# A change to a kernel

A Trainium2 kernel in raw Bass. Each change is traced through the code before it is run; then its result is given, and at the end why.

## The inputs

From the reference program:

~~~python
D_MODEL = 1024
BATCH = 1
SEQ = 256
DEPTH = 2
N_HEADS = 8
N_KV_HEADS = 2
HEAD_DIM = 64
Q_PER_KV = N_HEADS // N_KV_HEADS
ATTN_WIDTH = N_HEADS * HEAD_DIM
KV_WIDTH = N_KV_HEADS * HEAD_DIM
N_BRANCH = 3
CMP_LEN = 32
CMP_STRIDE = 16
CMP_HIDDEN = 128
SEL_LEN = 64
SEL_TOPK = 16
N_LOCAL_SEL = 2
WINDOW = 512
Q_BLOCK = 64
CONV_WIDTH = D_MODEL // 2
CONV_KERNEL = 31
MIX_WIDTH = ATTN_WIDTH + CONV_WIDTH
IN_WIDTH = ATTN_WIDTH + 6 * KV_WIDTH + N_HEADS * N_BRANCH + 2 * CONV_WIDTH
ROPE_THETA = 500000.0
ROPE_DIM = HEAD_DIM // 4
D_FF = 7 * D_MODEL // 2
N_EXPERTS = 8
TOP_K = 2
MOE_BLOCK = 128
EPS = 1e-6
GRID_W = 64
A_Q_HEADS = 8
A_KV_HEADS = 2
A_GROUP = A_Q_HEADS // A_KV_HEADS
B_HEADS = 4
B_V_DIM = 2 * HEAD_DIM
A_WIDTH = A_Q_HEADS * HEAD_DIM
B_WIDTH = B_HEADS * B_V_DIM
A_Q_COLS = A_Q_HEADS * HEAD_DIM
A_KV_COLS = A_KV_HEADS * HEAD_DIM
B_QK_COLS = 2 * B_HEADS * HEAD_DIM
B_V_COLS = B_HEADS * B_V_DIM
N_BRANCH_2 = 2
D_FF_2 = 2816
Q_BLOCK_2 = 128
N_ADA = 9
def setup_inputs(seed=0):
    out = dict(first_inputs(seed))
    for name, value in second_inputs(seed + 1).items():
        if name != "x":
            out[name + "_2"] = value
    return out
def setup_inputs(seed=0):
    import zlib
    import numpy as np
    out = dict(_drawn_inputs(seed))
    spreads = {}
    factors = {'q_norm_g': 5.51,
     'k_norm_g': 4.051,
     'cmp_pos_k': 7.368,
     'conv_ln_b': 3.064,
     'ada_b_2': 6.824,
     'norm_g_2': 8.0,
     'qk_g_2': 8.0,
     'lam_p_2': 4.784,
     'subln_g_2': 41.829,
     'b_gate_2': 52.912,
     'final_g_2': 8.274}
    for name, (base, spread) in spreads.items():
        noise = np.random.default_rng([zlib.crc32(name.encode()), seed]).standard_normal(out[name].shape)
        drawn = base * np.exp(spread * noise) if base else spread * noise
        out[name] = jnp.asarray(drawn.astype(out[name].dtype))
    for name, factor in factors.items():
        out[name] = (out[name] * factor).astype(out[name].dtype)
    return out
~~~

## The kernel

This version passes the check below. Parts that the changes do not touch are left out, as marked.

~~~python
import itertools
from contextlib import ExitStack
import numpy as np
import concourse.bass as bass
from concourse import mybir
ALU = mybir.AluOpType
ACT = mybir.ActivationFunctionType
F32 = mybir.dt.float32
I32 = mybir.dt.int32
U32 = mybir.dt.uint32
AX = mybir.AxisListType.X
MUL, ADD, SUB, MAX, MIN = ALU.mult, ALU.add, ALU.subtract, ALU.max, ALU.min
EQ = ALU.is_equal
P = 128
D = 1024
S = 256
NS = 4
EPS = 1e-6
# ... lines 19 to 22 left out
NCMP = 15
TWO_PI = 6.283185307179586
MAGIC = 12582912.0
CI, CO, CC, CM, CV, CF, CD, CA, CT, CR = np.cumsum([0, 128, 128, 128, 30, 2, 8, 512, 256, 128]).tolist()
# ... lines 27 to 29 left out
STAGES = ("mix1", "ffn1", "mix1", "moe", "ffn2", "mix2", "ffn2", "ffn2", "mix2", "ffn2")
# ... lines 31 to 57 left out
        self.sem = sem
# ... lines 59 to 65 left out
        self.sem, self.n = sem, 0
    def up(self):
        self.n += 1
        return self.sem, 1
    def last(self):
        return self.sem, self.n
class Ring:
    def __init__(self, tile, sems):
        self.tile, self.sems = tile, sems
        self.order, self.place, self.landed, self.given = [], {}, {}, {}
        self.filled = [0] * NS
    def plan(self, key, given, parts=1):
# ... lines 78 to 81 left out
        self.landed[key] = (self.sems[i % NS], self.filled[i % NS])
# ... lines 83 to 88 left out
    def view(self, key, c, n, at=0):
        return self.tile[:, self.place[key] % NS, at:at + c * n].rearrange("p (c n) -> p c n", c=c)
# ... lines 91 to 96 left out
def build(nc, A, out):
    with ExitStack() as ctx:
# ... lines 99 to 102 left out
        def signal(name, **per):
            return Signal(sem(name), **per)
        PS = ctx.enter_context(nc.psum_tensor("PS", [P, 8, 512], F32))
        ring = sb("ring", [P, NS, 4096])
        GS = sb("GS", [P, 8, 512])
        C = sb("C", [P, NCONST])
        X = sb("X", [P, 2, D])
        XT = sb("XT", [P, 8, S])
# ... lines 111 to 138 left out
        CACT = sb("CACT", [P, 2, 8])
# ... lines 140 to 142 left out
        CS = sb("CS", [P, 2, 3, 8])
        AN = sb("AN", [P, 4, 24])
        SM = sb("SM", [P, 512])
        MOSTI = sb("MOSTI", [P, 1], I32)
        ident = C[:, CI:CI + 128]
        ones = C[:, CO:CO + 128]
# ... lines 149 to 151 left out
        HB = M2[:, 2680:2840]
        KC15 = M2[:, 2840:2968]
        VC15 = M2[:, 2968:3096]
        KZC = SM[:, 200:264]
        KC = KZC.rearrange("p (v r n) -> p v r n", v=2, r=2)
        LN = GS[:, :, :].rearrange("p a n -> p (a n)")
# ... lines 158 to 160 left out
        SQ = LN[:, 1024:2048].rearrange("p (c n) -> p c n", c=4)
        MEAN, RS, RS2, RS3 = (LN[:, 2048 + 256 * i:2304 + 256 * i] for i in range(4))
        SQ12 = TMP[:, 0:1536].rearrange("p (b n) -> p b n", b=2)
        KZ1 = KZ[:, 0:2048].rearrange("p (k v r n) -> p k v r n", k=2, v=2, r=2)
        GT = SM[:, 16:64].rearrange("p (b n) -> p b n", b=2)
# ... lines 166 to 174 stand in the diff
        ADDS = [t for t in TAPS if t not in INITS]
        YP = PS[:, 2, :].rearrange("p (c n) -> p c n", c=2)
# ... lines 177 to 183 left out
        SS = [R[:, i:i + 512].rearrange("p (c n) -> p c n", c=4) for i in (7168, 7680, 4608, 5120)]
# ... lines 185 to 222 left out
        WO = GS[:, :, :].rearrange("p a n -> p (a n)")
# ... lines 224 to 227 left out
        for tile, names in enumerate(((("attn_norm_g", 16), ("ffn_norm_g", 16), ("norm_g_2", 48), ("b_gate_2", 32)),
                                      (("conv_b", 8), ("conv_ln_g", 8), ("conv_ln_b", 8)))):
# ... lines 230 to 233 left out
        def vcol(nm, l, c, per=8):
            tile, r, _ = ROWS[nm]
            return VC[:, tile, r + l * per + c:r + l * per + c + 1]
        s_zero, s_xin, s_c = sem("s_zero"), sem("s_xin"), sem("s_c")
        s_rows, s_rows2, s_small = sem("s_rows"), sem("s_rows2"), sem("s_small")
        N_ROWS, N_ROWS2, N_SMALL = 8 * 16, 6 * 16, 14 * 16
        s_setT, s_setC = sem("s_setT"), sem("s_setC")
        s_ang, s_rope, s_csig, s_cact = sem("s_ang"), sem("s_rope"), sem("s_csig"), sem("s_cact")
# ... lines 242 to 248 stand in the diff
        s_gbm = signal("s_gbm", ffn2=2, mix2=2)
        s_ts = signal("s_ts", ffn1=56, ffn2=44)
        s_ss = signal("s_ss", ffn1=4, ffn2=4)
        s_m, s_cq = signal("s_m", ffn1=98, ffn2=77), signal("s_cq", ffn1=98, ffn2=77)
        s_cp = signal("s_cp", ffn1=14, ffn2=11)
# ... lines 254 to 269 left out
        s_pja = signal("s_pja", mix1=12, mix2=5)
# ... lines 271 to 276 left out
        s_up = signal("s_up", mix1=4)
# ... lines 278 to 281 left out
        s_gels = signal("s_gels", mix1=1)
        s_gel = signal("s_gel", mix1=1)
# ... lines 284 to 296 left out
        s_kcT = signal("s_kcT", mix1=1)
        s_kcz = signal("s_kcz", mix1=1)
# ... lines 299 to 311 left out
        s_lnt = signal("s_lnt", mix1=1)
        s_hln = signal("s_hln", mix1=1)
        s_lnq = signal("s_lnq", mix1=1)
        s_lnv = signal("s_lnv", mix1=1)
        s_lnr = signal("s_lnr", mix1=1)
# ... lines 317 to 366 left out
        rg = Ring(ring, [sem(f"s_ring{i}") for i in range(NS)])
        ADA_SUM, ADA_OUT = {}, {}
        for st, first, batches in ((1, 0, 3), (4, 12, 2), (6, 20, 2), (7, 28, 2)):
# ... lines 370 to 375 left out
        AOUT = {4: 2, 5: 3, 6: 6, 7: 7, 8: 9, 9: 10}
# ... lines 377 to 383 stand in the diff
                rg.plan(("wo", st, h), s_wo(st, 3 + h))
        def plan_ffn(st, nf):
            n = nf // 2
            rg.plan(("gu", st, 0), made(st, 0, 4), parts=2)
            for j in range(n):
                if j + 1 < n:
                    rg.plan(("gu", st, j + 1), made(st, j + 1, 4), parts=2)
# ... lines 391 to 412 left out
        for st, kind in enumerate(STAGES):
# ... lines 414 to 433 left out
            return PS[:, B, at:at + 256].rearrange("p (u n) -> p u n", u=2)
# ... lines 435 to 440 stand in the diff
            return MODC[:, l, 24 * k + c:24 * k + c + 1]
# ... lines 442 to 447 left out
        def _(e):
            done = []
            def load(key, *parts):
# ... lines 451 to 454 left out
                for src, c, n, at in parts:
                    e.dma_start(rg.view(key, c, n, at), src).then_inc(rg.sem(key), 16)
# ... lines 457 to 473 left out
            def mix1(st, l):
                W = A["w_in"][l]
# ... lines 476 to 608 left out
        def _(e):
# ... lines 610 to 630 left out
            def scale(k, b):
                e.wait_ge(s_rstd, 2 * k + b + 1)
                e.activation(XS[b][:, 0:512], X[:, b, 0:512], ACT.Copy,
                             scale=SM[:, 6 + b:7 + b]).then_inc(s_xsa, 1)
            def squares(st):
                for b in range(2):
                    for h in range(2):
# ... lines 638 to 653 stand in the diff
                                     bias=shift_of(st, c)).then_inc(s_xta.sem, 1)
            def turn(st, gain, shift=None):
                base = 4 if st == 3 else 0
                for j in (0, 2):
                    e.wait_ge(*s_xtp(st, j + 1))
                    for c in (2 * j, 2 * j + 1):
                        src = PS[:, base + j, c % 2 * 256:c % 2 * 256 + 256]
                        if shift:
                            e.activation(XT[:, c, :], src, ACT.Identity, scale=gain(c),
                                         bias=shift(c)).then_inc(s_xta.sem, 1)
                        else:
                            e.activation(XT[:, c, :], src, ACT.Copy, scale=gain(c)).then_inc(s_xta.sem, 1)
            def gate_rows(st, B):
                for h in range(2):
                    e.wait_ge(*s_gbt(st, h + 1))
                    e.activation(GB[:, h * 512:h * 512 + 512], PS[:, B + h, :], ACT.Copy,
                                 scale=0.5).then_inc(s_gbm.sem, 1)
# ... lines 671 to 680 left out
            def ffn(st, F):
# ... lines 682 to 694 left out
                for j in range(F // 256):
# ... lines 696 to 703 left out
                    e.activation(SIG, CQ[:, 0, :, :].rearrange("p q n -> p (q n)"), ACT.Sigmoid).then_inc(s_sig.sem, 1)
                squares(st)
# ... lines 706 to 712 stand in the diff
                    e.activation(TMP[:, 3072 + 256 * ch:3328 + 256 * ch], PS[:, ch, 256:512],
                                 ACT.Sigmoid).then_inc(s_ups.sem, 1)
                done = []
                def taps(n):
                    for k, ch in TAPS[len(done):len(done) + n]:
                        m = len([t for t in done if t not in INITS])
                        h, w = HP[:, ch, k:k + 256], CW[:, 4 * l + ch, k:k + 1]
                        if (k, ch) in INITS:
                            e.wait_ge(*s_glu(st, UPS.index(ch) + 1))
                            e.activation(Y[:, ch, :], h, ACT.Identity, scale=w,
                                         bias=vcol("conv_b", l, ch, 4)).then_inc(s_y0.sem, 1)
                        else:
                            if m >= 8:
                                e.wait_ge(*s_cadd(st, m - 7))
                            e.activation(CTP[:, m % 8, :], h, ACT.Copy, scale=w).then_inc(s_ct.sem, 1)
                        done.append((k, ch))
                def projected(n):
                    b, i = PROJ[n]
                    e.wait_ge(*s_pj(st, n + 1))
                    for lo, hi, to in (((0, 512, 0),), ((0, 256, 768), (256, 384, 512), (384, 512, 1024)),
# ... lines 733 to 762 stand in the diff
                e.activation(HIDS, PS[:, 3, 0:256], ACT.Copy).then_inc(s_hids.sem, 1)
                e.wait_ge(*s_lnm(st, 1))
                e.activation(MEAN, PS[:, 0, 0:256], ACT.Copy, scale=1.0 / 512).then_inc(s_lnc.sem, 1)
# ... lines 766 to 770 left out
                for k in range(2):
# ... lines 772 to 775 left out
                    e.activation(KZ1[0:64, k, 1, 0, :], PS[0:64, B, 256:512], ACT.Copy).then_inc(s_k.sem, 1)
# ... lines 777 to 784 stand in the diff
                    so = 264 + 16 * (b * 3 + kind) + 4 * u
# ... lines 786 to 822 left out
            def moe(st):
# ... lines 824 to 833 left out
                def turned_h(n):
                    W = ROUNDS[n][2]
# ... lines 836 to 887 left out
            def mix2(st, l):
# ... lines 889 to 929 left out
                def exps(i):
# ... lines 931 to 939 left out
                    e.activation(PB[:, i % 2, 768:1024], s4[:, 3, :], ACT.Exp, bias=SM[:, so + 3:so + 4],
                                 scale=0.125, accum_out=SM[:, so + 7:so + 8]).then_inc(s_ex.sem, 1)
# ... lines 942 to 980 left out
            for l in range(2):
                st = 4 + 3 * l
                ffn(st, F2)
                mix2(st + 1, l)
# ... lines 985 to 996 stand in the diff
                    e.tensor_tensor(t, t, x, MUL).then_inc(*v.up())
                    e.wait_ge(*v.last())
                    w = e.scalar_tensor_tensor(out=y, in0=t, scalar=1.5, in1=y, op0=ADD, op1=MUL)
                    if sig and i == 2:
# ... lines 1001 to 1006 stand in the diff
                e.tensor_scalar(x, s0, -0.5 / D, -0.5 * EPS, MUL, ADD).then_inc(*v.up())
# ... lines 1008 to 1010 left out
                e.tensor_scalar(y.bitcast(I32), x.bitcast(I32), -0.5, 1597463007.0 - 2.0 ** 22 - 2.0 ** 30, MUL,
# ... lines 1012 to 1023 left out
            def turn(st, gain, shift=None):
                base = 4 if st == 3 else 0
                for j in (1, 3):
                    e.wait_ge(*s_xtp(st, j + 1))
                    for c in (2 * j, 2 * j + 1):
                        src = PS[:, base + j, c % 2 * 256:c % 2 * 256 + 256]
                        if shift:
                            e.tensor_scalar(XT[:, c, :], src, gain(c), shift(c), MUL, ADD).then_inc(s_xtv.sem, 1)
                        else:
                            e.tensor_scalar(XT[:, c, :], src, gain(c), None, MUL).then_inc(s_xtv.sem, 1)
# ... lines 1034 to 1038 left out
            def turned(st):
                for c in (2, 3, 6, 7):
# ... lines 1041 to 1047 stand in the diff
                                        ADD).then_inc(s_xtv.sem, 1)
            def t_sum(st, j, n):
                w = rg.view(("gu", st, j), 16, 256).rearrange("p (u c) n -> p u c n", u=2)
                b11, b12, b21, b22 = (w[:, :, 4 * k:4 * k + 4, P * m:P * m + P] for k in range(2) for m in range(2))
                t1, t2, t4 = TS[j % 2]
                if n == 1:
                    e.wait_ge(*rg.landed["gu", st, j])
# ... lines 1055 to 1057 left out
                elif n == 2:
# ... lines 1059 to 1090 left out
            def ada_out(b):
# ... lines 1092 to 1095 left out
                for l in range(2):
                    lo, hi = max(4 * b, 18 * l), min(4 * b + 4, 18 * l + 18)
# ... lines 1098 to 1158 left out
            def ffn1(st):
# ... lines 1160 to 1169 left out
            def ffn2(st):
# ... lines 1171 to 1182 left out
            def angles():
                an, k = AN[:, 0, :], AN[:, 1, :]
                e.wait_ge(s_small, N_SMALL)
                e.tensor_copy(POSF[:, :], POSI[:, :]).then_inc(*v.up())
                e.wait_ge(*v.last())
                e.tensor_tensor(an.rearrange("p (s j) -> p s j", j=8), bc(POSF[:, :], [P, 3, 8], (2,)),
                                bc(C[:, CF:CF + 8], [P, 3, 8], (1,)), MUL).then_inc(*v.up())
                c1 = 6.28125
                c2 = float(np.float32(TWO_PI - c1).view(np.uint32) & np.uint32(0xFFFFF000))
                c2 = float(np.uint32(int(c2)).view(np.float32))
                c3 = float(np.float32(TWO_PI - c1 - c2))
                for j, shift in ((0, 0.25), (1, 0.0)):
                    r = AN[:, 2 + j, :]
                    e.wait_ge(*v.last())
                    e.tensor_scalar(k, an, 1.0 / TWO_PI, shift, MUL, ADD).then_inc(*v.up())
                    e.wait_ge(*v.last())
                    e.tensor_scalar(k, k, MAGIC, None, ADD).then_inc(*v.up())
                    e.wait_ge(*v.last())
                    e.tensor_scalar(k, k, MAGIC, None, SUB).then_inc(*v.up())
                    for n, x in ((c1, an), (c2, r), (c3, r)):
                        e.wait_ge(*v.last())
                        e.scalar_tensor_tensor(out=r, in0=k, scalar=-n, in1=x, op0=MUL, op1=ADD).then_inc(*v.up())
                    e.wait_ge(*v.last())
                    e.tensor_scalar(r, r, TWO_PI * shift, 3.1415925, ADD, MIN).then_inc(*v.up())
                    e.wait_ge(*v.last())
                    e.tensor_scalar(r, r, -3.1415925, None, MAX).then_inc(s_ang, 1)
                    e.wait_ge(s_ang, j + 1)
            def rope8(x, n, np_, slot, ta, tb):
# ... lines 1211 to 1213 left out
                e.tensor_tensor(ta, w, bc(CS[0:np_, 0, slot, :], sh, (1, 1)), MUL).then_inc(*v.up())
                e.tensor_tensor(tb, w, bc(CS[0:np_, 1, slot, :], sh, (1, 1)), MUL).then_inc(*v.up())
# ... lines 1216 to 1218 left out
            def head_scale(st, ss, m, t, x, sh, flat, n):
                e.wait_ge(*v.last())
                e.tensor_scalar(m, ss, 1.0 / 64, EPS, MUL, ADD).then_inc(*v.up())
                rsqrt(ss, m, t)
                e.wait_ge(*v.last())
                e.tensor_tensor(x, x, bc(ss.rearrange("p (b h) -> p b h", b=sh[1]), sh, (3,)), MUL).then_inc(*v.up())
                e.wait_ge(*v.last())
# ... lines 1226 to 1232 stand in the diff
                    e.tensor_tensor(HP[:, ch, 30:286], TMP[:, 3072 + 256 * ch:3328 + 256 * ch], PS[:, ch, 0:256],
                                    MUL).then_inc(s_glu.sem, 1)
                y_done, done = {}, []
                def taps(n):
                    for k, ch in OWN[len(done):len(done) + n]:
                        h, w = HP[:, ch, k:k + 256], CW[:, 4 * l + ch, k:k + 1]
                        y = YP[:, ch - 2, :]
                        if k == 0:
                            e.wait_ge(*s_glu(st, UPS.index(ch) + 1))
                            e.tensor_scalar(y, h, w, vcol("conv_b", l, ch, 4), MUL, ADD).then_inc(*v.up())
                        else:
                            e.wait_ge(v.sem, y_done[ch])
                            t = e.scalar_tensor_tensor(out=y, in0=h, scalar=w, in1=y, op0=MUL, op1=ADD)
                            if k == 30:
                                t.then_inc(s_own.sem, 1)
                            else:
                                t.then_inc(*v.up())
                        y_done[ch] = v.n
                        done.append((k, ch))
                q12 = PRB[:, :, 0:768].rearrange("p b (h d) -> p b h d", d=64)
                def head_norm(b):
                    ss = SM[:, 64 + 12 * b:76 + 12 * b]
                    e.wait_ge(*s_sq12(st, b + 1))
                    e.tensor_reduce(ss, SQ12[:, b, :].rearrange("p (h d) -> p h d", d=64), AX, ADD).then_inc(*v.up())
                    e.wait_ge(*s_pool(st, 6))
                    head_scale(st, ss, SM[:, 400 + 12 * b:412 + 12 * b], SM[:, 424 + 12 * b:436 + 12 * b],
                               q12[:, b:b + 1], [P, 1, 12, 64], PRB[:, b:b + 1, 0:768], 12)
                def rotate(b):
# ... lines 1261 to 1280 stand in the diff
                    e.wait_ge(*s_kvT(st, q + 1))
# ... lines 1282 to 1286 left out
                    for u in range(2):
                        for hf in range(2):
                            win = ktv[:, u, 8 * hf:8 * hf + 120].rearrange("p (n m) -> p m n", m=8)
                            pos = bc(VC[:, 1, r + 8 * hf:r + 8 * hf + 8], [P, 8, 15], (2,))
# ... lines 1291 to 1302 stand in the diff
                u_gel = u
                e.memset(HB[:, 0:124], 0.0).then_inc(*v.up())
# ... lines 1305 to 1312 left out
                e.wait_ge(*v.last())
# ... lines 1314 to 1321 stand in the diff
                    e.wait_ge(*v.last())
# ... lines 1323 to 1326 left out
                    e.tensor_scalar(mk, ssk, 1.0 / 64, EPS, MUL, ADD).then_inc(*v.up())
                    rsqrt(ssk, mk, tk)
                    e.wait_ge(*v.last())
                    e.tensor_tensor(xk, xk, bc(ssk, [NCMP, 1, 2, 64], (3,)), MUL).then_inc(*v.up())
                    e.wait_ge(*v.last())
                    e.tensor_tensor(xk[:, 0], xk[:, 0], bc(QKG[0:NCMP, l, 1, :], [NCMP, 2, 64], (1,)), MUL).then_inc(*v.up())
                    ra = SM[0:NCMP, 104:136].rearrange("p (h t j) -> p h t j", t=2, j=8)
                    rb = SM[0:NCMP, 136:168].rearrange("p (h t j) -> p h t j", t=2, j=8)
                    rope8(xk[:, 0], 2, NCMP, 2, ra, rb).then_inc(*v.up())
                    e.wait_ge(*v.last())
                    e.tensor_copy(HB[0:NCMP, 0:64], KC15[0:NCMP, 64:128])
                    e.tensor_copy(HB[0:NCMP, 64:128], KC15[0:NCMP, 0:64]).then_inc(s_kcs.sem, 1)
# ... lines 1339 to 1377 left out
                for i in range(12):
                    soft(i)
                    if i >= 1:
# ... lines 1381 to 1396 stand in the diff
                            e.wait_ge(*s_lng(st, ch + 1))
# ... lines 1398 to 1400 left out
                        e.scalar_tensor_tensor(out=MT[:, 4:8, :], in0=SQ, scalar=1.0, in1=Y[:, :, :], op0=ADD,
# ... lines 1402 to 1411 left out
            def moe(st):
# ... lines 1413 to 1465 left out
                def turned_h(n):
                    W = ROUNDS[n][2]
# ... lines 1468 to 1696 left out
        def _(e):
            def mm(o, lhsT, rhs, first, last):
                return e.matmul(o, lhsT, rhs, start=first, stop=last)
            def setup():
# ... lines 1701 to 1706 left out
                for j in range(7):
# ... lines 1708 to 1714 stand in the diff
                    if b == 1 and mid:
                        mid()
                    e.wait_ge(s_xsa, 2 * st + b + 1)
                    e.wait_ge(s_xsv, 2 * st + b + 1)
                    for j in range(4):
                        for cc in range(2):
                            c = 2 * j + cc
                            w = e.transpose(PS[:, base + j, cc * 256 + b * P:cc * 256 + b * P + P], XS[b][:, c * P:c * P + P], ident)
                        if b == 1:
                            w.then_inc(s_xtp.sem, 1)
            def turn_block(st, b):
                e.wait_ge(s_xsa, 2 * st + b + 1)
                e.wait_ge(s_xsv, 2 * st + b + 1)
                for chunks in ((0, 1, 4, 5), (2, 3, 6, 7)):
                    for c in chunks:
                        w = e.transpose(turn_bank(st, b, c), XS[b][:, c * P:c * P + P], ident)
                    w.then_inc(s_xtp.sem, 1)
            def xt_ready(st, c):
                j, cc = divmod(max(c, 1), 2)
                e.wait_ge(*(s_xtv if j % 2 else s_xta)(st, 2 * (j // 2) + cc + 1))
# ... lines 1735 to 1753 left out
            def ffn(st, F):
                n = F // 256
                last = 2 * n - 1
                def product(j, m):
# ... lines 1758 to 1762 left out
                    wt, x = {1: (b11, a11), 2: (b21, a12), 3: (b22, SS[3]), 4: (t4, a22), 5: (t1, SS[0]), 6: (t2, SS[1]),
# ... lines 1764 to 1793 left out
                def down(f, b, h):
                    wt = rg.view(("dn", st, f // 2), 2, D)
# ... lines 1796 to 1805 left out
                for j in range(n):
# ... lines 1807 to 1810 left out
                    if 0 <= d < n - 2:
# ... lines 1812 to 1814 left out
                        e.wait_ge(*rg.landed["dn", st, d])
# ... lines 1816 to 1823 left out
                e.wait_ge(*rg.landed["dn", st, n - 2])
# ... lines 1825 to 1828 left out
                e.wait_ge(*rg.landed["dn", st, n - 1])
                e.wait_ge(*s_h(st, n))
                for h in range(2):
                    down(last - 1, 0, h)
# ... lines 1833 to 1854 stand in the diff
                    key = ("win", st, i)
                    wt = rg.view(key, 8, c1)
                    if b == 0:
                        e.wait_ge(*rg.landed[key])
                    if n >= 4:
                        e.wait_ge(*s_pja(st, 3 * n - 9))
                    for c in range(8):
                        w = mm(PS[:, 4 + n % 4, 0:c1], XT[:, c, b * P:b * P + P], wt[:, c, :], c == 0, c == 7)
# ... lines 1863 to 1871 stand in the diff
                                    w = e.transpose(PS[0:64, q, u * 256 + b * P:u * 256 + b * P + P],
                                                    PRB[:, b, 768 + 128 * q + u * 64:832 + 128 * q + u * 64], ident)
                            w.then_inc(s_kvT.sem, 1)
                e.wait_ge(*rg.landed["cmp", st])
                e.wait_ge(*s_pool(st, 2))
                for q in range(2):
                    w1 = rg.view(("cmp", st), 16, P, 2048 * q)
                    e.wait_ge(*s_cb(st, q + 1))
                    for m in range(16):
                        j = m % 4
                        w = mm(PS[32 * j:32 * j + 32, 3, q * P:q * P + P], CB[:, q, m, :], w1[:, m, :], m < 4, m >= 12)
# ... lines 1883 to 1885 left out
                for ch in range(4):
                    w = mm(PS[:, 0, 0:256], ones, Y[:, ch, :], ch == 0, ch == 3)
                w.then_inc(s_lnm.sem, 1)
                e.wait_ge(*s_hids(st, 1))
                for q in range(2):
# ... lines 1891 to 1897 stand in the diff
                    w.then_inc(s_qT.sem, 1)
                for k in range(2):
                    at = 512 + 128 * k
                    for b in range(2):
                        e.transpose(PS[:, 6 + k, b * P:b * P + P], PRB[:, b, at:at + 128], ident)
                        e.transpose(PS[0:64, 6 + k, 256 + b * P:256 + b * P + P], PRB[:, b, at + 64:at + 128], ident)
                        w = mm(PS[64:128, 6 + k, 256 + b * P:256 + b * P + P], PRB[:, b, at:at + 64], ident, True, True)
                    w.then_inc(s_kT.sem, 1)
                def scores(i):
                    b, kind, u = GROUPS1[i]
                    nk = NCMP if kind == 0 else P * (b + 1)
# ... lines 1909 to 1939 left out
                def values(i):
                    b, kind, u = GROUPS1[i]
                    kp = NCMP if kind == 0 else P
                    nkc = NKC1[i]
                    if i == 4:
                        e.wait_ge(*s_lnr(st, 1))
                        e.wait_ge(*s_kcz(st, 1))
                    for kc in range(nkc):
                        e.wait_ge(*s_pta(st, PT1[i] + kc + 1))
                        if kind == 0:
                            vv = VC15[0:NCMP, u * 64:u * 64 + 64]
                        else:
                            vv = PRB[:, kc, 896 + 128 * kind + u * 64:960 + 128 * kind + u * 64]
                        for r in range(2):
                            w = mm(PS[64 * r:64 * r + 64, 6 + b, 256 * u:256 * u + 256], vv,
# ... lines 1955 to 1957 left out
                def out(b, h, chunks):
                    key = ("wo", st, h)
                    wt = rg.view(key, 8, 512)
                    for c in chunks:
                        w = mm(PS[:, 2 * b + h, :], MT[:, c, b * P:b * P + P], wt[:, c, :], c == 4, c == 3)
                    if chunks[-1] == 3:
                        w.then_inc(s_wo.sem, 1)
                for i in range(12):
                    scores(i)
                    if i >= 2:
                        turn_p(i - 2)
                    if i >= 3:
                        values(i - 3)
                    if i == 1:
                        e.wait_ge(*s_gel(st, 1))
                        e.wait_ge(*s_k(st, 4))
                        for q in range(2):
                            for u in range(2):
                                w = mm(PS[0:NCMP, 6, 128 * q + u * 64:128 * q + u * 64 + 64],
                                       HB[:, 62 + 32 * q + u * 15:77 + 32 * q + u * 15], W2[:, 2 * l + q, :], True, True)
                        w.then_inc(s_kc.sem, 1)
                    if i == 4:
# ... lines 1980 to 1987 stand in the diff
                        w.then_inc(s_lnv.sem, 1)
                    if i == 9:
                        e.wait_ge(*s_conv(st, 1))
                        for h in range(2):
                            e.wait_ge(*rg.landed["wo", st, h])
# ... lines 1993 to 2014 left out
            def moe(st):
# ... lines 2016 to 2055 left out
                def wide(kind, n, bank, sig, mid=None):
                    ex, f, W = ROUNDS[n]
                    for q in range(4):
                        key = (kind, n, q)
                        wt = rg.view(key, 2, 4 * W)
# ... lines 2061 to 2087 left out
                def down(n):
# ... lines 2089 to 2095 left out
                    for j in range(4):
                        key = ("md", n, j)
                        wt = rg.view(key, nb, D)
# ... lines 2099 to 2152 left out
            def overflow(st):
# ... lines 2154 to 2156 left out
                for it in range(2 * NE):
# ... lines 2158 to 2168 left out
                    for s in range(7):
                        i = 7 * it + s
                        for u in range(2):
                            wt = WO.rearrange("p (c n) -> p c n", c=8)
# ... lines 2173 to 2182 left out
                        wt = WO.rearrange("p (c n) -> p c n", c=4)
# ... lines 2184 to 2198 left out
            def mix2(st, l):
                for n, (i, b) in enumerate(PROJ2):
                    c1 = min(512, 2304 - 512 * i)
                    key = ("win", st, i)
                    wt = rg.view(key, 8, c1)
# ... lines 2204 to 2235 left out
                def gate(u, B=7):
                    ab, ch = u % 2, u // 2
                    key = ("gate", st, u // 8, ab)
                    wt = rg.view(key, 8, 512)
# ... lines 2240 to 2357 left out
                for b in range(2):
                    for h in range(2):
# ... lines 2360 to 2362 left out
                        wt = rg.view(key, 8, 512)
# ... lines 2364 to 2403 left out
~~~

## The check

Each version is built for the chip and then run in the instruction-level simulator with its race detector on. The run must end, and the outputs must be finite and agree with the reference within bounds. A version can fail by a data race, a semaphore race, a deadlock, NaN or inf, wrong values, a read of memory that it has not written, or a refusal by the build. The simulator fills memory that was never written with NaN and refuses most reads of bytes that still belong to an earlier tile. The race detector takes semaphore waits and drains, with what follows from them, as order. Queue order serves between TensorE's matmuls and transposes, except in the row-tile case below; on another engine it does not order a compute instruction's write after an earlier compute instruction's read, whatever the distance. It also counts as data races, when nothing orders them, two engines on one PSUM bank and 32-partition quadrant, reads included; two matmuls from different row tiles of one tiling mode into one bank and quadrant; and two Pool instructions in which different Q7 cores both read or both write the same 16 partitions, the cores being counted from each operand's start partition. A wait on an engine's compute instruction covers its earlier compute instructions. Most reads of SBUF or PSUM bytes last written under another tensor's name are refused, padding included.

## Change 1, to the kernel above

~~~diff
--- before.py
+++ after.py
@@ -166,9 +166,9 @@
         GV = GT.rearrange("p b (h r) -> p b r h", r=3)
         HLN = SM[:, 384:392]
         UPS = (0, 2, 1, 3)
-        PROJ = ((0, 1), (1, 1), (0, 0), (0, 2), (1, 0), (1, 2))
-        OWN = [(k, 2) for k in range(10)] + [t for k in range(21) for t in ((k, 3), (k + 10, 2))]
-        OWN += [(k, 3) for k in range(21, 31)]
+        PROJ = ((0, 1), (0, 0), (0, 2), (1, 1), (1, 0), (1, 2))
+        OWN = [(k, 2) for k in range(22)] + [t for k in range(9) for t in ((k, 3), (k + 22, 2))]
+        OWN += [(k, 3) for k in range(9, 31)]
         TAPS = [(k, 0) for k in range(16)] + [t for k in range(15) for t in ((k, 1), (k + 16, 0))]
         TAPS += [(k, 1) for k in range(15, 31)]
         INITS = [(0, 0), (0, 1)]
@@ -242,7 +242,7 @@
         s_x = signal("s_x", mix1=4, ffn1=4, ffn2=4, mix2=4)
         s_sq, s_rstd, s_xsa, s_xsv = sem("s_sq"), sem("s_rstd"), sem("s_xsa"), sem("s_xsv")
         s_xtp = signal("s_xtp", mix1=4, ffn1=4, moe=4, ffn2=4, mix2=4)
-        s_xta = signal("s_xta", mix1=4, ffn1=12, moe=4, ffn2=12, mix2=12)
+        s_xta = signal("s_xta", mix1=12, ffn1=12, moe=4, ffn2=12, mix2=12)
         s_xtv = signal("s_xtv", mix1=4, ffn1=4, moe=4, ffn2=4, mix2=4)
         s_scale = signal("s_scale", ffn2=1, mix2=1)
         s_gbt = signal("s_gbt", ffn2=2, mix2=2)
@@ -377,7 +377,7 @@
         def plan_mix1(st):
             for f in range(2):
                 rg.plan(("up", st, f), s_up(st, 4))
-            for f, n in ((1, 2), (0, 5), (2, 6)):
+            for f, n in ((1, 4), (0, 5), (2, 6)):
                 rg.plan(("win", st, f), s_pj(st, n))
             rg.plan(("cmp", st), s_hp(st, 1), parts=2)
             for h in range(2):
@@ -435,6 +435,8 @@
         def mod_of(st):
             return divmod(st - 4, 3)
         def gain_of(st, c):
+            if STAGES[st] == "mix1":
+                return vcol("attn_norm_g", st // 2, c)
             return vcol("ffn_norm_g", 0, c) if st == 1 else SM[:, 8 + c:9 + c]
         def shift_of(st, c):
             l, k = mod_of(st)
@@ -638,16 +640,16 @@
                         e.wait_ge(*s_x(st, 2 * b + h + 1))
                         square(b, h)
                     scale(st + 1, b)
-                    if b == 0 and st + 1 < len(STAGES) and STAGES[st + 1] in ("ffn1", "ffn2", "mix2"):
+                    if b == 0 and st + 1 < len(STAGES) and STAGES[st + 1] != "moe":
                         turned(st + 1, 0, range(8))
             def turned(st, b, chunks):
-                if b == 0 and st > 1:
+                if b == 0 and st > 2:
                     e.wait_ge(*s_scale(st, 1))
                 for c in chunks:
                     if c in (0, 2):
                         e.wait_ge(*s_xtp(st, 2 * b + c // 2 + 1))
                     dst = XT[:, c, b * P:b * P + P]
-                    if st == 1:
+                    if st < 3:
                         e.activation(dst, turn_bank(st, b, c), ACT.Copy, scale=gain_of(st, c)).then_inc(s_xta.sem, 1)
                     else:
                         e.activation(dst, turn_bank(st, b, c), ACT.Identity, scale=gain_of(st, c),
@@ -706,7 +708,8 @@
             def mix1(st, l):
                 if l == 0:
                     e.wait_ge(s_setC, 5)
-                turn(st, lambda c: vcol("attn_norm_g", l, c))
+                    turned(st, 0, range(8))
+                turned(st, 1, (0, 1, 4, 5))
                 def up(n):
                     ch = UPS[n]
                     e.wait_ge(*s_up(st, n + 1))
@@ -733,30 +736,28 @@
                                        ((0, 128, 640), (128, 280, 1152)))[i]:
                         e.activation(PRB[:, b, to:to + hi - lo], PS[:, 4 + n % 4, lo:hi], ACT.Copy).then_inc(s_pja.sem, 1)
                 def squared(b):
-                    e.wait_ge(*s_pja(st, 9 + 3 * b))
+                    e.wait_ge(*s_pja(st, 6 + 6 * b))
                     e.activation(SQ12[:, b, :], PRB[:, b, 0:768], ACT.Square).then_inc(s_sq12.sem, 1)
                 for n in range(4):
                     up(n)
                     taps(8 if n < 3 else 6)
-                if l == 0:
-                    for j in range(2):
-                        e.wait_ge(s_ang, j + 1)
-                        e.activation(CS[:, j, :, :].rearrange("p s j -> p (s j)"), AN[:, 2 + j, :],
-                                     ACT.Sin).then_inc(s_rope, 1)
-                    e.wait_ge(s_small, N_SMALL)
-                    e.activation(CACT[:, 1, :], CACT[:, 0, :], ACT.Sigmoid).then_inc(s_csig, 1)
                 for n in range(6):
                     projected(n)
-                    if n % 2 == 0:
+                    if n < 4:
+                        if n == 2:
+                            squared(0)
                         taps(8)
-                    elif n == 1:
-                        taps(4)
-                    else:
-                        squared(n // 2 - 1)
-                    if n == 3:
+                    if n == 2 and l == 0:
+                        for j in range(2):
+                            e.wait_ge(s_ang, j + 1)
+                            e.activation(CS[:, j, :, :].rearrange("p s j -> p (s j)"), AN[:, 2 + j, :],
+                                         ACT.Sin).then_inc(s_rope, 1)
+                        e.wait_ge(s_small, N_SMALL)
+                        e.activation(CACT[:, 1, :], CACT[:, 0, :], ACT.Sigmoid).then_inc(s_csig, 1)
+                    if n == 4:
                         e.wait_ge(*s_own(st, 2))
                         e.activation(Y[:, 2:4, :], YP, ACT.Copy).then_inc(s_ycp.sem, 1)
-                        taps(4)
+                squared(1)
                 assert len(done) == len(TAPS)
                 e.activation(GT, PRB[:, :, 1280:1304], ACT.Sigmoid).then_inc(s_gt.sem, 1)
                 e.wait_ge(*s_hp(st, 1))
@@ -777,8 +778,8 @@
                     e.activation(KZ1[64:128, k, 0, 1, :], PS[64:128, B, 256:512], ACT.Copy).then_inc(s_k.sem, 1)
                     if k == 0:
                         e.wait_ge(*s_gelu(st, 1))
-                        e.activation(HB[:, 62:124], HB[:, 62:124], ACT.Sigmoid,
-                                     scale=2.0 * 0.7978845608028654).then_inc(s_gels.sem, 1)
+                        e.activation(HB[:, 62:124], HB[:, 62:124], ACT.Tanh,
+                                     scale=0.7978845608028654).then_inc(s_gels.sem, 1)
                 def exps(i):
                     b, kind, u = GROUPS1[i]
                     nk = NCMP if kind == 0 else P * (b + 1)
@@ -985,12 +986,10 @@
                 ffn(st + 2, F2)
         @block.vector
         def _(e):
-            def rsqrt(y, x, t, sig=None):
-                e.wait_ge(*v.last())
-                e.tensor_scalar(y.bitcast(I32), x.bitcast(I32), -0.5, 1597463007.0, MUL, ADD).then_inc(*v.up())
-                e.wait_ge(*v.last())
-                e.tensor_scalar(x, x, -0.5, None, MUL).then_inc(*v.up())
-                for i in range(3):
+            def rsqrt(y, x, t, parts=(0, 1, 2), sig=None):
+                if 0 in parts:
+                    estimate(y, x)
+                for i in parts:
                     e.wait_ge(*v.last())
                     e.tensor_tensor(t, y, y, MUL).then_inc(*v.up())
                     e.wait_ge(*v.last())
@@ -1001,6 +1000,11 @@
                         w.then_inc(sig.sem, 1)
                     else:
                         w.then_inc(*v.up())
+            def estimate(y, x):
+                e.wait_ge(*v.last())
+                e.tensor_scalar(y.bitcast(I32), x.bitcast(I32), -0.5, 1597463007.0, MUL, ADD).then_inc(*v.up())
+                e.wait_ge(*v.last())
+                e.tensor_scalar(x, x, -0.5, None, MUL).then_inc(*v.up())
             def norm(k, b):
                 s0, s1, x, y = (SM[:, c:c + 1] for c in (2 * b, 2 * b + 1, 4 + b, 6 + b))
                 e.wait_ge(s_sq, 4 * k + 2 * b + 2)
@@ -1041,7 +1045,7 @@
                     if c == 2:
                         e.wait_ge(*s_xtp(st, 4))
                     dst = XT[:, c, P:2 * P]
-                    if st == 1:
+                    if st < 3:
                         e.tensor_scalar(dst, turn_bank(st, 1, c), gain_of(st, c), None, MUL).then_inc(s_xtv.sem, 1)
                     else:
                         e.tensor_scalar(dst, turn_bank(st, 1, c), gain_of(st, c), shift_of(st, c), MUL,
@@ -1226,7 +1230,7 @@
                 gains = bc(G12[:, 0:n, :].rearrange("p h d -> p (h d)"), [P, sh[1], 64 * n], (1,))
                 e.tensor_tensor(flat, flat, gains, MUL).then_inc(*v.up())
             def mix1(st, l):
-                turn(st, lambda c: vcol("attn_norm_g", l, c))
+                turned(st)
                 def glue(n):
                     ch = UPS[n]
                     e.wait_ge(*s_ups(st, n + 1))
@@ -1261,20 +1265,26 @@
                     ra = TMP[:, 1536 + 384 * b:1728 + 384 * b].rearrange("p (h t j) -> p h t j", t=2, j=8)
                     rb = TMP[:, 1728 + 384 * b:1920 + 384 * b].rearrange("p (h t j) -> p h t j", t=2, j=8)
                     rope8(q12[:, b], 12, P, b, ra, rb).then_inc(s_rot.sem, 1)
+                if l == 0:
+                    angles()
                 e.wait_ge(*s_pool(st, 1))
                 glue(0)
                 glue(1)
-                taps(6)
+                taps(12)
                 glue(2)
-                taps(4)
+                taps(10)
                 glue(3)
-                if l == 0:
-                    angles()
-                taps(52)
+                taps(40)
                 assert len(done) == len(OWN)
                 r0, r1 = ROWS["conv_ln_g"][1] + 4 * l, ROWS["conv_ln_b"][1] + 4 * l
                 e.tensor_scalar(HLN[:, 0:4], VC[:, 1, r0:r0 + 4], 0.5, None, MUL).then_inc(*v.up())
                 e.tensor_scalar(HLN[:, 4:8], VC[:, 1, r1:r1 + 4], 0.5, None, MUL).then_inc(s_hln.sem, 1)
+                head_norm(0)
+                if l == 0:
+                    e.wait_ge(s_csig, 1)
+                    e.tensor_tensor(CACT[:, 1, :], CACT[:, 0, :], CACT[:, 1, :], MUL).then_inc(s_cact, 1)
+                    e.wait_ge(s_rope, 2)
+                rotate(0)
                 for q in range(2):
                     src = PS[0:64, q, :].rearrange("p (n t) -> p t n", t=2)
                     kt = KVT[:, q, :]
@@ -1291,12 +1301,6 @@
                             w = e.tensor_tensor(CB[:, q, 8 * hf:8 * hf + 8, 15 * u:15 * u + 15], win, pos, ADD)
                             if u == 1 and hf == 1:
                                 w.then_inc(s_cb.sem, 1)
-                head_norm(0)
-                if l == 0:
-                    e.wait_ge(s_csig, 1)
-                    e.tensor_tensor(CACT[:, 1, :], CACT[:, 0, :], CACT[:, 1, :], MUL).then_inc(s_cact, 1)
-                    e.wait_ge(s_rope, 2)
-                rotate(0)
                 head_norm(1)
                 rotate(1)
                 x, u = HB[:, 0:62], HB[:, 62:124]
@@ -1314,8 +1318,8 @@
                 e.tensor_tensor(u, u, x, MUL).then_inc(s_gelu.sem, 1)
                 def compressed():
                     e.wait_ge(*s_kc(st, 1))
-                    e.tensor_copy(KC15[0:NCMP, :], PS[0:NCMP, 6, 0:128]).then_inc(*v.up())
-                    e.tensor_copy(VC15[0:NCMP, :], PS[0:NCMP, 6, 128:256]).then_inc(*v.up())
+                    e.tensor_scalar(KC15[0:NCMP, :], PS[0:NCMP, 6, 0:128], 0.5, None, MUL).then_inc(*v.up())
+                    e.tensor_scalar(VC15[0:NCMP, :], PS[0:NCMP, 6, 128:256], 0.5, None, MUL).then_inc(*v.up())
                     xk = KC15[0:NCMP, :].rearrange("p (b h d) -> p b h d", b=1, d=64)
                     sqk = HB[0:NCMP, 0:128].rearrange("p (b h d) -> p b h d", b=1, d=64)
                     ssk, mk, tk = (SM[0:NCMP, c:c + 2].rearrange("p (b h) -> p b h", b=1) for c in (100, 168, 184))
@@ -1381,16 +1385,17 @@
                         scaled(i - 1)
                     if i == 0:
                         e.wait_ge(*s_gels(st, 1))
-                        e.tensor_tensor(u_gel, x, u_gel, MUL).then_inc(s_gel.sem, 1)
+                        e.scalar_tensor_tensor(out=u_gel, in0=u_gel, scalar=1.0, in1=x, op0=ADD, op1=MUL).then_inc(s_gel.sem, 1)
                     if i == 3:
                         compressed()
                     if i == 4:
                         compressed_turned()
-                    if i == 5:
                         e.wait_ge(*s_lnv(st, 1))
                         e.tensor_scalar(RS, PS[:, 6, 0:256], 1.0 / 512, EPS, MUL, ADD).then_inc(s_lnr.sem, 1)
                         e.wait_ge(*s_lnr(st, 1))
-                        rsqrt(RS2, RS, RS3, s_lnt)
+                        rsqrt(RS2, RS, RS3, (0,))
+                    if i == 5:
+                        rsqrt(RS2, RS, RS3, (1, 2), s_lnt)
                     if i == 8:
                         e.wait_ge(*s_hln(st, 1))
                         for ch in range(4):
@@ -1708,7 +1713,7 @@
                     e.transpose(PS[:, 4, 32 * j:32 * j + 31], CWR[:, j // 4, (j % 4) * P:(j % 4) * P + P],
                                 ident[0:31, 0:31])
                 e.transpose(PS[:, 4, 224:255], CWR[:, 1, 3 * P:4 * P], ident[0:31, 0:31]).then_inc(s_setT, 1)
-                e.wait_ge(s_setC, 4)
+                e.wait_ge(s_setC, 5)
             def turn(st, mid=None):
                 base = 4 if st == 3 else 0
                 for b in range(2):
@@ -1833,22 +1838,35 @@
                     down(last, 0, h).then_inc(s_y.sem, 1)
                 for h in range(2):
                     for f in range(last - 3, last + 1):
-                        if h == 1 and f == last - 1 and st + 1 < len(STAGES) and STAGES[st + 1] in ("ffn2", "mix2"):
+                        if h == 1 and f == last - 1 and st + 1 < len(STAGES):
                             turn_block(st + 1, 0)
                         w = down(f, 1, h)
                     w.then_inc(s_y.sem, 1)
             def mix1(st, l):
-                turn(st)
-                for n, ch in enumerate(UPS):
-                    for q in range(2):
-                        if n == 0:
-                            e.wait_ge(*rg.landed["up", st, q])
-                        wt = rg.view(("up", st, q), 8, 512)
-                        for c in range(8):
-                            if n == q == 0:
-                                xt_ready(st, c)
-                            w = mm(PS[:, ch, q * 256:q * 256 + 256], wt[:, c, ch * P:ch * P + P], XT[:, c, :], c == 0, c == 7)
-                    w.then_inc(s_up.sem, 1)
+                def up(n, q, lo, hi):
+                    ch, wt = UPS[n], rg.view(("up", st, q), 8, 512)
+                    if n == lo == 0:
+                        e.wait_ge(*rg.landed["up", st, q])
+                    for c in range(8):
+                        if n == q == lo == 0:
+                            e.wait_ge(*s_xta(st, c + 1))
+                        w = mm(PS[:, ch, q * 256 + lo:q * 256 + hi], wt[:, c, ch * P:ch * P + P], XT[:, c, lo:hi], c == 0, c == 7)
+                    return w
+                if st == 0:
+                    turn_block(st, 0)
+                up(0, 0, 0, P)
+                up(0, 1, 0, P)
+                up(1, 0, 0, P)
+                turn_block(st, 1)
+                e.wait_ge(*s_xta(st, 12))
+                e.wait_ge(*s_xtv(st, 4))
+                up(0, 0, P, 2 * P)
+                up(0, 1, P, 2 * P).then_inc(s_up.sem, 1)
+                up(1, 0, P, 2 * P)
+                up(1, 1, 0, 2 * P).then_inc(s_up.sem, 1)
+                for n in (2, 3):
+                    up(n, 0, 0, 2 * P)
+                    up(n, 1, 0, 2 * P).then_inc(s_up.sem, 1)
                 def projection(n):
                     b, i = PROJ[n]
                     c1 = (512, 512, 280)[i]
@@ -1863,9 +1881,9 @@
                     w.then_inc(s_pj.sem, 1)
                 for n in range(6):
                     projection(n)
-                    if n == 2:
+                    if n == 4:
                         e.wait_ge(*s_glu(st, 4))
-                        e.wait_ge(*s_pja(st, 6))
+                        e.wait_ge(*s_pja(st, 9))
                         for q in range(2):
                             for u in range(2):
                                 for b in range(2):
@@ -1891,7 +1909,7 @@
                     w = mm(PS[:, 3, 256 + 32 * q:288 + 32 * q], HIDS[:, q * P:q * P + P], C[:, CE:CE + 32], True, True)
                 w.then_inc(s_hid.sem, 1)
                 for b in range(2):
-                    e.wait_ge(*s_pja(st, 10 + 2 * b))
+                    e.wait_ge(*s_pja(st, 6 + 6 * b))
                     e.wait_ge(*s_rot(st, b + 1))
                     for pr in range(4):
                         w = e.transpose(PS[:, 4 + b, pr * P:pr * P + P], PRB[:, b, pr * P:pr * P + P], ident)
@@ -1980,8 +1998,6 @@
                         e.wait_ge(*s_kcs(st, 1))
                         e.transpose(PS[:, 6, 256:256 + NCMP], KC15[0:NCMP, :], ident[0:NCMP, 0:NCMP])
                         e.transpose(PS[:, 6, 272:272 + NCMP], HB[0:NCMP, 0:128], ident[0:NCMP, 0:NCMP]).then_inc(s_kcT.sem, 1)
-                    if i == 5:
-                        e.wait_ge(*s_kcz(st, 1))
                         e.wait_ge(*s_lnq(st, 1))
                         for ch in range(4):
                             w = mm(PS[:, 6, 0:256], ones, SQ[:, ch, :], ch == 0, ch == 3)
~~~

### Trace

1. The hunks, in order.
- `PROJ`, `OWN`: new projection order, new tap order for channels 2 and 3.
- `s_xta`: mix1 count 4 to 12.
- `plan_mix1`: slot ("win",1) is released at `s_pj` 4 instead of 2.
- `gain_of`: mix1 branch to `attn_norm_g`.
- ScalarE `squares`/`turned`: mix1 uses `turned`; `st < 3` takes the Copy path; the `s_scale` wait applies for st > 2.
- ScalarE `mix1`: `turned` calls, `squared` waits, tap counts, Sin block, `Y[:, 2:4]` copy.
- Sigmoid to Tanh on `HB[:, 62:124]`.
- VectorE `rsqrt` split into parts, with `estimate`.
- VectorE `turned`, `mix1`: `angles` first, tap counts, `head_norm(0)`/`rotate(0)` ahead of the `kvT` block.
- `KC15`/`VC15` scaled by 0.5; `u_gel` formula; the `RS` read of bank 6 moves from i == 5 to i == 4.
- TensorE: `s_setC` 5; `turn_block` for every next stage in `ffn`; `up` split by token block; `kvT` transposes at n == 4; `s_pja` waits; the `lnv` matmuls move to i == 4 and lose `e.wait_ge(*s_kcz(st, 1))`.

2. Signal counts. ScalarE increments `s_xta` 8 times for b = 0 and 4 times for `(0, 1, 4, 5)`: 12. For st 2 the first 8 come from `squares(1)`, since `STAGES[2] != "moe"`. VectorE `turned` gives 4 on `s_xtv`. Two `turn_block` calls give 2 + 2 = 4 on `s_xtp`. `s_up` is incremented after `up(0,1,P,2P)`, `up(1,1,0,2P)`, n = 2 and n = 3: 4, in `UPS` order. The constants agree. For st 2 TensorE needs `turn_block(2, 0)` from `ffn(1)`; the relaxed condition supplies it. `ffn` runs at st 1, 4, 6, 7, 9; st 6 to 7 and 4 to 5 were already covered, and 9 is excluded by the length test.

3. `s_pja` values. `projected` increments 1, 3, 2 times for i = 0, 1, 2. New order i = 1, 0, 2, 1, 0, 2 gives running totals 3, 4, 6, 9, 10, 12.
- `squared(0)` waits for 6, called after n = 2; `PRB[:, 0, 0:768]` is written by n = 0, 1, 2. Covered.
- `squared(1)` waits for 12, after n = 5. Covered.
- `3 * n - 9`: n = 4 reuses bank 4 and waits for 3, the copies of n = 0. n = 5 reuses bank 5 and waits for 6, past the 4 needed.
- The `kvT` transposes read `PRB[:, b, 768:1024]`, written by i = 1 for b = 0 (n = 0) and b = 1 (n = 3): total 9, as waited.
- The `qT` transposes into banks 4 and 5 wait for 6 and 12; bank 4 was last read by `projected(4)` at count 10. For b = 0 the wait of 6 is too low alone. TensorE has already waited on `s_hids`, which ScalarE raises after all six `projected` calls, and that wait covers the earlier copies.

4. Ring release. ("win",1) is last read at n = 3 (count 4), ("win",0) at n = 4 (5), ("win",2) at n = 5 (6). First uses come in the order 1, 0, 2, each with b == 0, so the `landed` waits hold. With `NS = 4`, ("win",2) reuses the slot of ("up",0), released at `s_up` 4, which TensorE reaches before any projection. No cycle arises.

5. Taps. ScalarE: 8+8+8+6 = 30, then 4 × 8 = 32, total 62 = `len(TAPS)`. VectorE: `OWN` has 22 + 18 + 22 = 62; calls give 12 + 10 + 40. The first 22 are channel 2, glued by `glue(1)`; channel 3 starts after `glue(3)`. Channel 2 runs k = 0..21 then 22..30; channel 3 runs 0..8 then 9..30. `s_own` reaches 2 inside `taps(40)`, which needs nothing from the projections, so ScalarE's wait at n == 4 is met.

6. Deadlock on VectorE's reorder? `head_norm(0)` waits `s_sq12` 1, raised at ScalarE n == 2. `s_csig` and `s_rope` follow at n == 2 and need `s_ang`, raised at the head of VectorE's `mix1`. `s_kvT` needs `s_pja` 9, at ScalarE n = 3. ScalarE's taps wait on `s_cadd`, whose producer is left out. On the printed lines no wait points back.

7. Split `up` groups. Each `up` call is a whole group of 8 matmuls, `start` at c == 0, over its own columns. The Trainium skill, "PSUM — Partial Sum Buffer", states that the first matmul of a group clears written-bits and leaves data. Finished groups in banks 0 and 2 keep their values. The body of `turn_bank` is left out, so whether its banks meet 0 or 2 cannot be traced.

8. Arithmetic. sigmoid(2a) = (1 + tanh a)/2, so `(u_gel + 1) * x` is twice the old value; the `W2` matmul is linear and the 0.5 on `KC15`, `VC15` restores it. `rsqrt` with `(0,)` then `(1, 2)` runs the estimate once and three iterations; `sig` fires at i == 2. The call in `head_scale` uses the defaults. Values agree.

9. Bank 6 at i == 4. TensorE now issues:
`e.transpose(PS[:, 6, 272:272 + NCMP], ...).then_inc(s_kcT.sem, 1)`, then `e.wait_ge(*s_lnq(st, 1))`, then four `mm(PS[:, 6, 0:256], ones, SQ[:, ch, :], ...)`.
Who reads the transposed keys in bank 6, columns 256:287? `compressed_turned()`, on VectorE at its i == 4; its body is left out, and it stands before the `s_lnv` wait. The removed line `e.wait_ge(*s_kcz(st, 1))` was the printed wait between the transposes and these matmuls. The results in PSUM must be evacuated by VectorE or ScalarE after `s_kcT`, and `s_kcz` is the signal that TensorE's `values(4)` waits on before writing `6 + b`.

10. Does another wait order that read before the matmuls? `values(4)` runs at loop i = 7, too late. The only wait left is `s_lnq`. For it to cover the read, it would have to be raised after `compressed_turned`. Its producer is left out. It guards `SQ`, the squared centred `Y`, which follows `MEAN`, formed on ScalarE right after the `HIDS` copy and before the attention loop. In VectorE's printed loop, `compressed_turned()` is followed directly by the `s_lnv` wait, so VectorE raises no `s_lnq` between them; a later VectorE increment would deadlock. An earlier increment does not cover the read. So the matmuls write bank 6 on all 128 partitions while the reader of columns 256:287 is released by `s_kcT`. The same skill page warns that two engines on one bank and quadrant collide even at disjoint columns. Neither access is ordered before the other.

11. The rest of bank 6. The matmuls overwrite columns 0:256, read by `compressed()`; `s_kcs` is raised at its end and TensorE waits for it first, so that read is covered. VectorE's `RS` read follows `s_lnv`, and `values(4)` waits for `s_lnr` before writing the bank again.

12. Weighing. Counts, release points and arithmetic close. The `turn_bank` banks and `s_cadd` are unseen. The one printed fault is the lost `s_kcz` wait: TensorE writes to bank 6 unordered against the evacuation of the key transposes in the same bank. The detector goes by order, so it should report this on any schedule, in stage 0. The forecast is a data race on PSUM bank 6.

Verdict before the run: it fails with a data race (chance of passing: 14 in 100).

### Result

The version failed with a data race.

~~~text
PsumBankConflict: PSUM bank conflict (core 0): DVE READ(PS) and the earlier PE WRITE(PS) both use PSUM bank 6, partitions 0-31, and nothing orders them: the earlier instruction is PE instruction #292 and engine DVE is only synchronized with PE instructions through #288.
Prior Instruction I-9801 :  PE Matmult out=[dt.float32@PS_set+3072:[[4096, 128], [1, 256]]] in=[dt.float32@GS_set+1792:[[4096, 128], [1, 256]], dt.float32@C_set+128:[[1736, 128], [1, 128]]] start_tensor_calc=False stop_tensor_calc=True tile_size=(128, 128) tile_position=(0, 0)  update:S[s_lnv]++1
Current Instruction I-4310 : DVE TensorCopy wait:S[s_kcT]>=1 out=[dt.float32@SM_set+200:[[512, 64], [1, 15]]] in=[dt.float32@PS_set+3328:[[4096, 64], [1, 15]]] 
~~~

## Trying a fix

Steps 9 and 10 found it: DVE I-4310 reads `PS_set+3328`, bank 6 column 256, released by `s_kcT` (PE #288), while `lnv` matmuls #289 to #292 write `PS_set+3072`. The deleted `s_kcz` wait must stand between transposes and matmuls, now at `i == 4`.

~~~diff
--- before.py
+++ after.py
@@ -1999,4 +1999,5 @@
                         e.transpose(PS[:, 6, 256:256 + NCMP], KC15[0:NCMP, :], ident[0:NCMP, 0:NCMP])
                         e.transpose(PS[:, 6, 272:272 + NCMP], HB[0:NCMP, 0:128], ident[0:NCMP, 0:NCMP]).then_inc(s_kcT.sem, 1)
+                        e.wait_ge(*s_kcz(st, 1))
                         e.wait_ge(*s_lnq(st, 1))
                         for ch in range(4):
~~~

The wait holds the four matmuls until the turned keys have left bank 6. VectorE reaches `compressed_turned()` after `soft(4)` and `scaled(3)`, whose scores TensorE issued already, and before its `s_lnv` wait, so no cycle should arise. No count changes. The remaining risk is a fault in a later stage that the stop in stage 0 hid, above all in `turn_block(2, 0)` and the banks of `turn_bank`. Passing is likely. Chance of passing: 79 in 100.

The patched version passed the check.

The run confirms that the restored wait closes the race, with no deadlock and no second fault in the simulator; the patched version was not run on a chip. The patch cures the fault. It takes back one deleted line and gives up the overlap of the four matmuls with the key copies. A return of the block to `i == 5` behind the same wait was not tried. That `s_kcz` follows the copies, and what `soft` and `scaled` need, rests on left-out lines.

## Why change 1 failed

The deciding rule comes from the message and from the Trainium skill, "PSUM — Partial Sum Buffer": two engines must not use one bank and quadrant unordered, even at disjoint columns. Before the change, the wait at the head of the `i == 5` block held the matmuls back, likely until the copies had ended.

On a chip (not run), an overlap in time would by that page raise `PSUM_COLLISION` and likely corrupt the copied keys.

The trace in hindsight. Steps 9 and 10 hold and decided the case. They rested on the left-out body of `compressed_turned()` and the left-out producer of `s_lnq`; the message confirms the VectorE reader released by `s_kcT` alone. The totals 3, 4, 6, 9, 10, 12 and the tap counts of 62 recount correctly. Steps 6 and 7 left `s_cadd` and `turn_bank` unseen; the patched version changes neither and passes, so those doubts close in the simulator.

To carry over. When a matmul group is moved earlier and a wait goes with the removed block, list every other engine still reading or writing that PSUM bank in the quadrants that the group writes, at any columns, and find the wait that orders each such access before the new write.
